# A change to a kernel

A Trainium2 kernel in Tile. Each change is traced through the code before it is run; then its result is given, and at the end why.

## The inputs

From the reference program:

~~~python
D_MODEL = 1024
BATCH = 1
SEQ = 256
DEPTH = 1
CHUNK = 64
HEAD_DIM = 64
N_HEADS_SB = 4
N_HEADS_CH = 8
CONV_CH = 256
CONV_WIDTH = 3
N_PREV_CHUNKS = 8
BAND = (N_PREV_CHUNKS + 1) * CHUNK
REL_CLIP = 128
Q_BLOCK = 128
D_SB = N_HEADS_SB * HEAD_DIM
D_CH = N_HEADS_CH * HEAD_DIM
D_MIX = D_SB + D_CH + CONV_CH
D_IN = 3 * D_SB + 3 * D_CH + 3 * CONV_CH
N_OUT_GROUPS = D_MIX // HEAD_DIM
D_FF = ((8 * D_MODEL // 3 + 255) // 256) * 256
EPS = 1e-6
GMLP_WIDTH = 768
GMLP_GROUPS = 4
GMLP_GROUP_DIM = GMLP_WIDTH // GMLP_GROUPS
GMLP_CHUNK = 128
HEADS_PER_GROUP = 4
DILATED_GROUPS = ((128, 1), (512, 4), (2048, 16))
N_ATTN_GROUPS = 3
N_ATTN_HEADS = N_ATTN_GROUPS * HEADS_PER_GROUP
ATTN_WIDTH = N_ATTN_HEADS * HEAD_DIM
ATTN_OUT_WIDTH = HEADS_PER_GROUP * HEAD_DIM
ATTN_BLOCK = 128
ROPE_THETA = 500000.0
ROT_DIM = HEAD_DIM // 4
N_BRANCHES = 2
IN_WIDTH = 2 * GMLP_WIDTH + 3 * ATTN_WIDTH + N_BRANCHES * D_MODEL
D_FF_2 = 2816
_drawn_inputs = setup_inputs
def setup_inputs(seed=0):
    out = dict(first_inputs(seed))
    for name, value in second_inputs(seed + 1).items():
        if name != "x":
            out[name + "_2"] = value
    return out
def setup_inputs(seed=0):
    import zlib
    import numpy as np
    out = dict(_drawn_inputs(seed))
    spreads = {}
    factors = {'q_norm_w': 4.219,
     'k_norm_w': 5.337,
     'out_norm_w': 3.388,
     'ffn_norm_w': 4.665,
     'mix_norm_g_2': 7.198,
     'gmlp_norm_g_2': 27.676,
     'ffn_norm_g_2': 16.537,
     'conv_b_2': 47.222,
     'final_norm_g_2': 8.111,
     'b_spatial_2': 3.419}
    for name, (base, spread) in spreads.items():
        noise = np.random.default_rng([zlib.crc32(name.encode()), seed]).standard_normal(out[name].shape)
        drawn = base * np.exp(spread * noise) if base else spread * noise
        out[name] = __import__('jax').numpy.asarray(drawn.astype(out[name].dtype))
    for name, factor in factors.items():
        out[name] = (out[name] * factor).astype(out[name].dtype)
    return out
~~~

## The kernel

This version passes the check below. Parts that the changes do not touch are left out, as marked.

~~~python
from contextlib import ExitStack
import numpy as np
import concourse.bass as bass
import concourse.tile as tile
from concourse import mybir
F32 = mybir.dt.float32
F32R = mybir.dt.float32r
BF16 = mybir.dt.bfloat16
I32 = mybir.dt.int32
AF = mybir.ActivationFunctionType
ALU = mybir.AluOpType
AX = mybir.AxisListType
P = 128
D = 1024
DFF = 2816
NSTEP = DFF // 256
EPS = 1e-6
BIG = 3.0e38
RING = 8
NRAW = 4
LEAD1 = 7
LEAD = 4
END_N = 8
END_LEAD = 2
FINE = 2
WARM = 9
CV_ENG = "pool"
BIAS_ENG = "pool"
START = {1: ("xT10",), 3: ("xT01",), 4: ("xT11",), 5: ("vec",), 6: ("X0",), 7: ("X1",), 8: ("W", "cst"), 9: ("rel",), 16: ("cw",)}
D_ISSUE, D_LAT, D_BYTE, T0 = 0.45, 1.4, 1 / 330e3, 0.7
BLOCKS = {n: 256 * i for i, n in enumerate(("qa", "ka", "va", "q0", "q1", "k0", "k1", "v0", "v1", "gb", "gc", "xc"))}
ORDER1 = [("q0", "q1"), ("k0", "k1"), ("v0", "v1"), ("qa", "ka"), ("gc", "xc"), ("gb", "va")]
Y_ROWS = (256, 512, 0, 768)
ORDER4 = [("qk", 0), ("qk", 1), ("qk", 2), ("v", 0), ("v", 1), ("z", 0), ("z", 1), ("z", 2),
          ("gB", 0), ("gB", 1), ("gA", 0), ("gA", 1), ("bB", 0), ("bB", 1), ("bA", 0), ("bA", 1)]
TWO_PI = 6.283185307179586
ALIGN = 512
V_ATTN, V_OUT, V_FFN, V_MIX, V_FFN2 = 0, 8, 16, 24, 32
V_QN, V_KN, V_BS, V_CW, V_CB = 40, 41, 42, 46, 112
V_N = 134
C_W, C_NEGT, C_SB, C_TRIL, C_DIL, C_INV = 0, 258, 386, 514, 642, 1410
C_N = 1418
TABLES = {
# ... lines 44 to 50 left out
LAT = {
# ... lines 52 to 55 left out
def by_half(chunks):
    count = {"bA": 3, "bB": 1}
    seq = [(n, c, u) for us in ((0, 1), (2, 3)) for n, c in chunks[:2] for u in us]
    return seq + [(n, c, u) for n, c in chunks[2:] for u in range(count.get(n, 4))]
SEQ1 = by_half([("in", c) for c in range(6)])
# ... lines 61 to 63 left out
def forward_seq(kind):
    seq = [("u", s, u) for us in ((0, 1), (2, 3)) for s in (0, 1) for u in us]
    for s in range(2, NSTEP):
        seq += [(kind, s, u) for u in range(4)] + [("d", s - 2, c) for c in range(2)]
    return seq + [("d", s, c) for c in range(2) for s in (NSTEP - 2, NSTEP - 1)]
SEQF = {"f1": forward_seq("m"), "f2": forward_seq("m")}
def plan():
    units = []
    cols = {"qk": 1536, "v": 3072, "gA": 3840, "gB": 4864}
    arrays = {"in": "w_in", "out": "w_out", "out2": "w_out_2", "bA": "w_branch_a_2", "bB": "w_branch_b_2"}
    def plain(seq):
        for name, c, u in seq:
            w = arrays.get(name, "w_in_2")
            n = 256 if (name, c) == ("v", 1) else 512
            if name == "in":
                parts = [(w, 256 * u, BLOCKS[b], 256) for b in ORDER1[c]]
            else:
                parts = [(w, Y_ROWS[u] if name == "out" else 256 * u, cols.get(name, 0) + 512 * c, n)]
            units.append(((name, c, u), n, parts))
    def forward(tag, gate, up, down):
        for kind, s, u in SEQF[tag]:
            if kind == "u":
                parts = [(w, 256 * u, c + 256 * s, 256) for w, c in (gate, up)]
            elif kind == "m":
                w, c = (gate, up)[u // 2]
                parts = [(w, 512 * (u % 2) + 256 * i, c + 256 * s, 256) for i in (0, 1)]
            else:
                parts = [(down, 256 * s, 512 * u, 512)]
            units.append(((tag + kind, s, u), 512, parts))
    plain(SEQ1)
    plain(SEQ2)
    forward("f1", ("w_gate", 0), ("w_up", 0), "w_down")
# ... lines 96 to 99 left out
PLAN = plan()
class Cell:
    def __init__(self, t=0.0):
        self.w = t
        self.r = t
        self.eng = None
        self.reng = None
class T:
    def __init__(self, ap, cell=None, slot=None):
        self.ap = ap
        self.cell = cell or Cell()
        self.slot = slot
    def __getitem__(self, idx):
        return T(self.ap[idx], self.cell)
    def part(self, idx):
        return T(self.ap[idx], Cell(self.cell.r))
    def f32(self):
        return T(self.ap.bitcast(F32), self.cell)
    def re(self, s, **kw):
        return T(self.ap.rearrange(s, **kw), self.cell)
    def bc(self, axis, shape):
        return T(self.ap.unsqueeze(axis).to_broadcast(shape), self.cell)
class Op:
    __slots__ = ("eng", "cost", "ins", "outs", "fn", "table", "nbytes")
    def __init__(self, eng, cost, ins, outs, fn, table=None, nbytes=0):
        self.eng, self.cost, self.fn, self.table, self.nbytes = eng, cost, fn, table, nbytes
        self.ins = [x.cell for x in ins if isinstance(x, T)]
        self.outs = [x.cell for x in outs if isinstance(x, T)]
def raw(x):
    return x.ap if isinstance(x, T) else x
def fsize(x):
    n = 1
    for s in list(raw(x).shape)[1:]:
        n *= s
    return n
class Kit:
    def __init__(self, nc, pool, psum):
        self.nc, self.pool, self.psum = nc, pool, psum
        self.clk = {e: T0 for e in ("pe", "act", "dve", "pool", "dma")}
        self.wire = 0.0
        self.streams = []
        self.groups = {}
        self.events = set()
        self.n = 0
        self.table = None
    def group(self, name, count, psum=False):
        self.groups[name] = [[f"{name}_{i}", True, 0.0, None, psum] for i in range(count)]
    def place(self, name, view):
        self.groups[name] = [[name, True, 0.0, None, view]]
    def get(self, name, shape, dtype=F32):
        g = self.groups[name]
        while True:
            free = [s for s in g if s[1]]
            if free:
                break
            yield None
        for s in free:
            if s[3] is not None:
                s[2] = max(s[2], s[3].w, s[3].r)
        s = min(free, key=lambda s: s[2])
        s[1] = False
        self.n += 1
        if isinstance(s[4], T):
            s[3] = Cell(s[2])
            return T(s[4].ap, s[3], s)
        pool = self.psum if s[4] else self.pool
        t = pool.tile(list(shape), dtype, tag=s[0], name=f"{s[0]}_{self.n}", bufs=1)
        s[3] = Cell(s[2])
        return T(t[tuple(slice(None) for _ in shape)], s[3], s)
    def two(self, name, shape):
        while sum(s[1] for s in self.groups[name]) < 2:
            yield None
        x = yield from self.get(name, shape)
        y = yield from self.get(name, shape)
        return x, y
    def free(self, t, *parts):
        for p in parts:
            t.slot[2] = max(t.slot[2], p.cell.w, p.cell.r)
        t.slot[1] = True
    def until(self, *names):
        while not all(n in self.events for n in names):
            yield None
    def done(self, *names):
        self.events.update(names)
    def spawn(self, prio, gen):
        self.streams.append([prio, gen, None])
    def mm(self, *items, also=(), more=0.0):
        cost, ins, outs = more, list(also), []
        for out, a, b, start, stop in items:
            n = fsize(b)
            dt = raw(b).dtype
            if dt == F32R:
                cost += 0.0135 + 0.4167e-3 * n
            elif dt == BF16:
                cost += 0.42e-3 * max(n, 64)
            elif raw(out).shape[0] == 64 or raw(a).shape[0] == 64:
                cost += 0.108 if n <= 128 else 2 * 0.422e-3 * n
            else:
                cost += 0.224 if n <= 128 else 4 * 0.422e-3 * n
            ins += [a, b]
            outs.append(out)
        def fn():
            for out, a, b, start, stop in items:
                self.nc.tensor.matmul(raw(out), raw(a), raw(b), start=start, stop=stop, skip_group_check=True)
        return Op("pe", cost, ins, outs, fn)
    def tr(self, ident, *items):
        def fn():
            for out, a in items:
                self.nc.tensor.transpose(raw(out), raw(a), raw(ident))
        return Op("pe", 0.108 * len(items), [a for _, a in items], [o for o, _ in items], fn)
    def act(self, out, in_, func=AF.Copy, scale=1.0, bias=None, accum=None):
        cost = 0.04 + 0.89e-3 * fsize(in_) + 0.09 * (isinstance(scale, T) + isinstance(bias, T) + (accum is not None))
        def fn():
            kw = {}
            if bias is not None:
                kw["bias"] = raw(bias)
            if accum is not None:
                kw["accum_out"] = raw(accum)
            self.nc.scalar.activation(raw(out), raw(in_), func, scale=raw(scale), **kw)
        return Op("act", cost, [in_, scale, bias], [out, accum], fn, TABLES.get(func))
    def _ew(self, eng, meth, cost, ins, outs, *a, **kw):
        e = self.nc.vector if eng == "dve" else self.nc.gpsimd
        def fn():
            getattr(e, meth)(*[raw(x) for x in a], **{k: raw(v) for k, v in kw.items()})
        return Op(eng, cost, ins, outs, fn)
    def cost(self, eng, n, scalar=None, pow=False):
        if pow:
            return 0.34 + 0.157 * n
        if eng == "pool":
            return 0.28 + 2.2e-3 * n
        return 0.065 + 1.05e-3 * n + 0.055 * isinstance(scalar, T)
    def tt(self, out, a, b, op, eng="dve"):
        return self._ew(eng, "tensor_tensor", self.cost(eng, fsize(out), pow=op == ALU.pow), [a, b], [out], out, a, b, op)
    def ts(self, out, a, s1, op0, s2=None, op1=None, eng="dve", fast=False):
        kw = {"op0": op0}
        if op1 is not None:
            kw["op1"] = op1
        return self._ew(eng, "tensor_scalar", self.cost(eng, fsize(out) // (1 + fast), s1), [a, s1, s2], [out], out, a, s1, s2, **kw)
    def stt(self, out, a, s, b, op0, op1, eng="dve"):
        return self._ew(eng, "scalar_tensor_tensor", self.cost(eng, fsize(out), s), [a, s, b], [out],
                        out, a, s, b, op0=op0, op1=op1)
    def copy(self, out, a, eng="dve"):
        return self._ew(eng, "tensor_copy", self.cost(eng, fsize(out)), [a], [out], out, a)
    def memset(self, out, v, eng="dve"):
        return self._ew(eng, "memset", self.cost(eng, fsize(out)), [], [out], out, v)
    def ttr(self, out, a, b, init, accum):
        return self._ew("dve", "tensor_tensor_reduce", self.cost("dve", fsize(out)), [a, b, init], [out, accum],
                        out=out, in0=a, in1=b, scale=-1.0, scalar=init, op0=ALU.add, op1=ALU.min, accum_out=accum)
    def sqsum(self, out, a, scale, init, accum):
        return self._ew("dve", "tensor_tensor_reduce", self.cost("dve", fsize(out)), [a, init], [out, accum],
                        out=out, in0=a, in1=a, scale=scale, scalar=init, op0=ALU.mult, op1=ALU.add, accum_out=accum)
    def red(self, out, a):
        return self._ew("dve", "tensor_reduce", self.cost("dve", fsize(a)), [a], [out], out, a, axis=AX.X, op=ALU.add)
    def recip(self, out, a):
        return self._ew("dve", "reciprocal", 0.07 + 8e-3 * fsize(a), [a], [out], out, a)
    def evac(self, out, a, scale=None):
        if self.clk["act"] < self.clk["dve"]:
            return self.act(out, a, AF.Copy, 1.0 if scale is None else scale)
        if scale is None:
            return self.copy(out, a)
        return self.ts(out, a, scale, ALU.mult)
    def dma(self, out, in_, eng="dma", nbytes=None):
        if nbytes is None:
            nbytes = 4
            for s in raw(out).shape:
                nbytes *= s
        def fn():
            (self.nc.scalar if eng == "act" else self.nc.sync).dma_start(raw(out), raw(in_))
        return Op(eng, D_ISSUE, [in_], [out], fn, nbytes=nbytes)
    def ready(self, op):
        t = self.clk[op.eng]
        for c in op.ins:
            t = max(t, c.w + LAT.get((c.eng, op.eng), 0.1))
        for c in op.outs:
            t = max(t, c.w + LAT.get((c.eng, op.eng), 0.1), c.r + (LAT.get((c.reng, op.eng), 0.1) if c.reng != op.eng else 0.0))
        if op.table is not None and op.table != self.table:
            t += 1.3
        return t
# ... lines 278 to 318 left out
def build(ctx, tc, a):
    nc = tc.nc
    pool = ctx.enter_context(tc.tile_pool(name="sb", bufs=1))
    psum = ctx.enter_context(tc.tile_pool(name="ps", bufs=1, space=bass.MemoryType.PSUM))
    dram = ctx.enter_context(tc.tile_pool(name="dr", bufs=1, space=bass.MemoryType.DRAM))
    ctx.enter_context(tc.manual_schedule())
    k = Kit(nc, pool, psum)
    TS = (0, 1)
# ... lines 327 to 336 left out
    def fixed(name, shape, dtype=F32):
        size = 2 if dtype == BF16 else 4
        n = int(np.prod(shape[1:]))
        full = -(-n * size // ALIGN) * ALIGN // size
        t = pool.tile([P, full], dtype, tag=name, name=name, bufs=1)
        v = t[:, 0:n]
        if len(shape) > 2:
            names = "abcde"[:len(shape) - 1]
            v = v.rearrange(f"p ({' '.join(names)}) -> p {' '.join(names)}", **dict(zip(names, shape[1:])))
        return T(v)
    X = [fixed(f"X{t}", [P, D]) for t in TS]
    XB = [fixed(f"xb{h}", [P, 2, 2, 4, P], F32R) for h in (0, 1)]
# ... lines 349 to 351 left out
    XH = [[X[t].part((slice(None), slice(512 * h, 512 * h + 512))) for h in (0, 1)] for t in TS]
    W = fixed("W", [P, P])
# ... lines 354 to 366 left out
    def stat(n):
        i = stat_n[0]
        stat_n[0] += n
        assert stat_n[0] <= 256
        return T(stats.ap[:, i:i + n])
    MMN, NUN, width, src_of = {}, {}, [], []
    at = 0
    for key, n, _ in PLAN:
# ... lines 375 to 380 left out
    NU = len(width)
# ... lines 382 to 388 left out
    def halves(tile_, p):
        return [tile_.part((slice(None), slice(i, i + 1))) for i in (0, 1)] if p < FINE else [tile_]
    def kpart(h, j):
        return h[j][:, 0] if len(h) == 2 else h[0][:, j]
    def load_stream():
        def first(*names):
            for n in names:
                if n == "vec":
                    yield k.dma(vec, a["vec"])
                    k.done("vec")
                elif n == "W":
                    yield k.dma(W, a["cst"][:, C_W + 2:C_W + P + 2])
                    k.done("x0")
                else:
                    k.done("go_" + n)
                    yield from k.until(n)
# ... lines 405 to 429 left out
    def lo_stream():
        for p in range(NU):
            while hi_n.get(p, 0) == 0:
                yield None
            w = yield from k.get("wlo", [P, 2, width[p]], F32R)
            wlo[p] = (w, halves(w, p))
            for i, d in enumerate(wlo[p][1]):
                while hi_n[p] <= i:
                    yield None
                yield k.tt(d, rawt[p][1][i], whi[p][1][i].f32(), ALU.subtract)
            k.free(rawt.pop(p)[0])
            lo_n[p] = 2
    def lead(p):
        if p < len(SEQ1) + len(SEQ2) + 8:
            return LEAD1
        return LEAD if p < NU - END_N else END_LEAD
    def use(t, key, xs, ps, start, stop, cols=None):
# ... lines 447 to 450 left out
        items = []
# ... lines 452 to 462 left out
        while p not in lo_n:
# ... lines 464 to 471 left out
        ps = [MMN[key][0] for key in keys]
# ... lines 473 to 486 left out
    def flat(x):
        return [x[0]] + x[1]
# ... lines 489 to 512 left out
    both = set()
    def rsqrt_of(ss, n, scale):
        yield k.ts(ss, ss, scale, ALU.mult, EPS, ALU.add, eng="pool")
        yield k.tt(ss, ss, half[:, :n], ALU.pow, eng="pool")
    def sum_sq(t, h, tag, ss):
        junk = yield from k.get("xw", [P, 512], BF16)
        yield k.act(junk, XH[t][h], AF.Square, accum=ss[h])
# ... lines 520 to 543 left out
    def split_T(t, h, src, pt, wcol, tag):
        x = yield from k.get(f"xh{h}_{t}", [P, 2, 4, P], F32R)
        pt[h] = (x, x.part((slice(None), 0)), x.part((slice(None), 1)))
        yield from split_into(src, pt[h][1], pt[h][2], wcol, f"{tag}{t}_{h}")
    def kx(pt, kt):
        return (pt[kt // 4][1][:, kt % 4], pt[kt // 4][2][:, kt % 4])
    def normed(t, h, pt, wcol, tag, ss, ps=None):
        if ps is not None:
            yield k.tt(XH[t][h], ps, XH[t][h], ALU.add)
            k.free(ps)
        k.spawn(0, sum_sq(t, h, tag, ss))
        yield from split_T(t, h, XH[t][h], pt, wcol + 4 * h, tag)
    def run_units(t, seq, pt, tag, fin, src=None):
        live = {}
        last = {(0 if u < 2 else 1): i for i, (name, c, u) in enumerate(seq) if name[0] != "b"}
        for i, (name, c, u) in enumerate(seq):
            key = (name, c)
            if key not in live:
                acc = yield from k.get(f"acc{t}", [P, MMN[(name, c, u)][1]])
                live[key] = [acc, 0]
            if name[0] == "b":
                xs = yield from src(name, c, u)
            else:
                if u < 2 and (t, tag) == (0, "n1"):
                    yield from k.until(f"px{t}{2 * u}", f"px{t}{2 * u + 1}")
                    xs = [PX[t][2 * u], PX[t][2 * u + 1]]
                else:
                    yield from k.until(f"{tag}{t}_{u // 2}")
                    xs = [kx(pt, 2 * u), kx(pt, 2 * u + 1)]
            ps, n = live[key]
            yield from use(t, (name, c, u), xs, ps, n == 0, n == NUN[key] - 1)
            live[key][1] += 1
            if i == last.get(u // 2) and name[0] != "b":
                k.free(*pt[u // 2])
            if n == NUN[key] - 1:
                fin(name, c, live.pop(key)[0])
    def group_norm(dst, src, g, sq, sc=None):
        ss = stat(g)
        yield k.act(sq, src, AF.Square)
        v3 = lambda x: x if len(x.ap.shape) == 3 else x.re("p (g d) -> p g d", d=64)
        yield k.red(ss, v3(sq))
        yield from rsqrt_of(ss, g, 1.0 / 64)
        yield k.tt(v3(dst), v3(src), ss.bc(2, [P, g, 64]), ALU.mult)
    S1 = [dict() for _ in TS]
    kTa, kTb = {}, {}
    def sb_attn(t):
# ... lines 590 to 611 left out
        for kt in range(t, -1, -1):
# ... lines 613 to 621 left out
            banks.append(b)
            sps.append(sp)
        parts = []
        for sp in sps:
# ... lines 626 to 629 left out
            yield k.tt(hl[1], sp, hl[0].f32(), ALU.subtract)
            parts.append(hl)
        for i, b in enumerate(banks):
            for n in (0, 1):
                if i == 1:
                    yield k.mm((b, negOr, parts[0][n], False, False))
                yield k.mm((b, negTr, parts[i][n], False, n == 1))
        for hl in parts:
            for x in hl:
                k.free(x)
        k.free(qT)
        for i, b in enumerate(banks):
            yield k.act(sps[i], b, AF.Exp)
            if i:
# ... lines 644 to 646 left out
        o = b.re("p a b -> p (a b)")[:, 0:256]
        items = []
        for h in range(4):
            for i, kt in enumerate(range(t, -1, -1)):
                items.append((o[:, 64 * h:64 * h + 64], sps[i][:, h], S1[kt]["va"][:, 64 * h:64 * h + 64],
                              h == 0 and i == 0, h == 3 and kt == 0))
        yield k.mm(*items)
        k.free(sps[0])
        if t:
# ... lines 656 to 664 left out
    def ch_attn(t):
        s1 = S1[t]
        if t == 0:
            kt_ = yield from k.get("kTb", [P, 4, 2 * P])
            kTb[0] = kt_
            kTb["p"] = [kt_.part((slice(None), slice(None), slice(P * i, P * i + P))) for i in TS]
        else:
            yield from k.until("kTb0")
        qT = yield from k.get(f"qTb{t}", [P, 4, P])
        for i in range(2):
            yield from k.until(f"p1{'qk'[i]}0{t}", f"p1{'qk'[i]}1{t}", "sbc")
            src = s1["qkb"][i]
            sq = yield from k.get("xw", [P, 512])
            yield from group_norm(src, src, 8, sq)
            k.free(sq)
            b = yield from k.get("work", [P, 4, P])
            yield k.tr(ident, *[(b[:, j], src[:, P * j:P * j + P]) for j in range(4)])
            yield k.evac(qT if i == 0 else kTb["p"][t], b, qk8[:, i:i + 1])
            k.free(b)
        k.free(s1["qkb_t"], *s1["qkb"])
        k.done(f"kTb{t}")
        yield from k.until("cA1", f"p1v0{t}", f"p1v1{t}")
        s1["chn"], s1["chg"] = 0, set()
        nh = 2 if t else 4
        nk = t + 1
        den = stat(8)
        for g in range(0, 8 // nh, 2):
            k.spawn(0, ch_scores(t, g, nh, nk, qT, den))
        while s1["chn"] < 8:
            yield None
        k.free(qT)
        k.done(f"chat{t}")
        if t:
            k.free(kTb[0])
            k.free(S1[0]["vb"])
            k.free(S1[1]["vb"])
            k.free(CA[0])
    def ch_scores(t, g, nh, nk, qT, den):
        bs = yield from k.two("work", [P, nh, nk, P])
        full = kTb[0]
        hs = [range(e, 8, 2) if nh == 4 else (2 * g + e, 2 * g + e + 2) for e in (0, 1)]
        items = []
        for i in range(nh):
            for e in (0, 1):
                h = hs[e][i]
                r = slice(64 * e, 64 * e + 64)
                items.append((bs[e][:, i].re("p a b -> p (a b)"), qT[r, h // 2],
                              T(full.ap[r, h // 2, 0:P * nk], kTb["p"][nk - 1].cell), i == 0, i == nh - 1))
        yield k.mm(*items)
        for e in (0, 1):
            k.spawn(0, ch_heads(t, g + e, list(hs[e]), nk, bs[e], T(den.ap[:, (g + e) * nh:(g + e) * nh + nh])))
    def ch_heads(t, g, heads, nk, b, den):
        s1 = S1[t]
        nh = len(heads)
        s = yield from k.get("s", [P, nh, nk, P])
        mn = stat(nh)
        mns = [T(mn.ap[:, i:i + 1]) for i in range(nh)]
        bias = CA[0]
        for i in range(nh):
            yield k.ttr(s[:, i].re("p a b -> p (a b)"), b[:, i].re("p a b -> p (a b)"),
                        bias[:, heads[i], 256 - P * nk:256], BIG, mns[i])
        for i in range(nh):
            yield k.act(s[:, i], s[:, i], AF.Exp, scale=-1.0, bias=mns[i], accum=den[:, i:i + 1])
        bt = b.re("p a k b -> p (a k) b")
        yield k.tr(ident, *[(b[:, i, kt], s[:, i, kt]) for i in range(nh) for kt in range(nk)])
        pt = yield from k.get("pt", [P, nh, nk, P])
        yield k.evac(pt, b)
        k.free(s)
        yield k.recip(den, den)
        o = b.re("p a k b -> p (a k b)")[:, 0:64 * nh]
        items = []
        for i in range(nh):
            h = heads[i]
            for kt in range(nk):
                items.append((o[:, 64 * i:64 * i + 64], pt[:, i, kt], S1[kt]["vb"][:, 64 * h:64 * h + 64],
                              i == 0 and kt == 0, i == nh - 1 and kt == nk - 1))
        yield k.mm(*items)
        k.free(pt)
        yc = s1["yc"][g]
        yield k.tt(yc, o.re("p (g d) -> p g d", d=64), den.bc(2, [P, nh, 64]), ALU.mult)
        k.free(b)
        sq = yield from k.get("xw", [P, nh, 64])
        yield from group_norm(yc, yc, nh, sq)
        k.free(sq)
        s1["chn"] += nh
        s1["chg"].add(g)
        if nh == 2 and {0, 1} <= s1["chg"] or s1["chn"] == 8:
            k.done(f"ych{t}a")
        if s1["chn"] == 8:
            k.done(f"ych{t}b")
    def cv_mix(t):
        s1 = S1[t]
        sh = s1["sh"]
        yield from k.until(f"p1xc{t}", "cB1")
        hc = s1["hc"]
        for j in (1, 2):
            yield k.dma(sh[j][j:112 + j], hc[0:112])
            yield k.dma(sh[j][112 + j:P], hc[112:P - j])
            if t == 0:
                yield k.dma(S1[1]["sh"][j][0:j], hc[P - j:P])
        w = [CB[0][:, 256 * j:256 * j + 256] for j in range(3)]
        k.done(f"carry{t}")
        acc = s1["gc"]
        yield k.tt(acc, hc, w[2], ALU.mult)
        if t:
            yield from k.until("carry0")
        for j in (1, 2):
            yield k.tt(sh[j], sh[j], w[2 - j], ALU.mult, eng=CV_ENG)
            yield k.tt(acc, acc, sh[j], ALU.add)
        if t:
            k.free(CB[0])
        k.free(s1["sh_t"], sh[1], sh[2])
        ycv = s1["y"][2]
        yield from k.until(f"p1gb{t}")
        yield k.tt(ycv, acc, s1["gb"], ALU.mult)
        k.free(s1["uvA"], s1["gb"], s1["gc"], s1["hc"])
        sq = yield from k.get("xw", [P, 256])
        yield from group_norm(ycv, ycv, 4, sq)
        k.free(sq)
        k.done(f"ycv{t}")
    S2 = [dict() for _ in TS]
    def rope(t, v, nh):
        x = v.re("p (h d) -> p h d", d=64)[:, :, 0:16]
        tmp = yield from k.get("xw", [P, 2, nh, 16])
        cs = trig[:, t, 0].bc(1, [P, nh, 16])
        sn = trig[:, t, 1].bc(1, [P, nh, 16])
        sw = T(x.ap.rearrange("p h (a b) -> p h a b", a=2)[:, :, ::-1, :], x.cell)
        yield k.tt(tmp[:, 0], x, cs, ALU.mult)
        yield k.tt(tmp[:, 1].re("p h (a b) -> p h a b", a=2), sw, sn.re("p h (a b) -> p h a b", a=2), ALU.mult)
        yield k.tt(x, tmp[:, 0], tmp[:, 1], ALU.add)
        k.free(tmp)
    def dil_attn(t):
        s2 = S2[t]
# ... lines 798 to 808 left out
        for c in range(3):
            yield from k.until(f"qk{t}{c}", "rope")
            src = s2["qk"][c]
            yield from rope(t, src, 8)
            b = yield from k.get("work", [P, 4, P])
            yield k.tr(ident, *[(b[:, j], src[:, P * j:P * j + P]) for j in range(4)])
            if c == 0:
# ... lines 816 to 832 left out
        for i in range(2):
            k.spawn(0, dil_pair(t, i))
        while s2["n"] < 2:
            yield None
        k.done(f"ybT{t}")
# ... lines 838 to 841 left out
            k.free(s2k["b"], *s2k["bp"])
            for i in TS:
                k.free(S2[i]["v0"])
                k.free(S2[i]["v1"])
    s2k = {}
    def q_of(t, h):
        r = slice(64 * (h % 2), 64 * (h % 2) + 64)
        p = h // 2
        s2 = S2[t]
        return s2["qa"][r, p] if p < 2 else s2["qb"][r, p - 2]
    def k_of(h, t, n):
        r = slice(64 * (h % 2), 64 * (h % 2) + 64)
        p = h // 2
        base, parts = (s2k["a"], s2k["ap"]) if p < 2 else (s2k["b"], s2k["bp"])
        q = p if p < 2 else p - 2
        return T(base.ap[r, q, 0:n * P], parts[t].cell)
    def v_of(t, h):
        s2 = S2[t]
        return s2["v0"][:, 64 * h:64 * h + 64] if h < 8 else s2["v1"][:, 64 * h - 512:64 * h - 448]
    def dil_scores(t, i, bs):
        nk = t + 1
        flat3 = lambda x: x.re("p a b -> p (a b)")
        out = []
        for e in (0, 1):
            s = yield from k.get("s", [P, 3 * nk, P])
            out.append((s, stat(1), stat(1)))
        masks = C2["dil"] if t == 0 else C2["dil2"]
        steps = [(0, 1, 2)] if t == 0 else [(0, 1), (2,)]
        for n, gs in enumerate(steps):
            o = nk * gs[0]
            yield k.mm(*[(flat3(bs[e][:, nk * g - o:nk * g - o + nk]), q_of(t, 4 * g + 2 * i + e),
                          k_of(4 * g + 2 * i + e, t, nk), g == gs[0], g == gs[-1]) for g in gs for e in (0, 1)])
            for e in (0, 1):
                s, m0, m1 = out[e]
                w = nk * len(gs)
                yield k.ttr(flat3(s[:, o:o + w]), flat3(bs[e][:, 0:w]), masks[:, P * o:P * (o + w)],
                            m0 if n else BIG, m1 if n else m0)
        for e in (0, 1):
            s, m0, m1 = out[e]
            k.spawn(0, dil_head(t, 2 * i + e, s, bs[e], m1 if len(steps) == 2 else m0))
    def dil_head(t, j, s, b, mn):
        s2 = S2[t]
        nk = t + 1
        den = stat(1)
        yield k.act(s, s, AF.Exp, scale=-1.0, bias=mn, accum=den)
        yield k.recip(den, den)
        yield k.ts(s, s, den, ALU.mult, fast=True)
        pt = yield from k.get("pt", [P, 3 * nk, P])
        lo = 0
        while lo < 3 * nk:
            n = min(4, 3 * nk - lo)
            yield k.tr(ident, *[(b[:, i], s[:, lo + i]) for i in range(n)])
            yield k.evac(pt[:, lo:lo + n], b[:, 0:n])
            lo += n
        k.free(s)
        k.free(b)
        s2["pt", j] = pt
    def dil_pair(t, i):
        s2 = S2[t]
        nk = t + 1
        while not sem["pair"]:
            yield None
        sem["pair"] -= 1
        bs = yield from k.two("work", [P, 4 if t else 3, P])
        yield from dil_scores(t, i, bs)
        while not all(("pt", j) in s2 for j in (2 * i, 2 * i + 1)):
            yield None
        b = yield from k.get("work", [P, P])
        items = []
        for g in range(3):
            for kt in range(nk):
                for e in (0, 1):
                    items.append((b[64 * e:64 * e + 64], v_of(kt, 4 * g + 2 * i + e), s2["pt", 2 * i + e][:, g * nk + kt],
                                  g == 0 and kt == 0, g == 2 and kt == nk - 1))
        yield k.mm(*items)
        for e in (0, 1):
            k.free(s2["pt", 2 * i + e])
        sem["pair"] += 1
        hh, ll = s2["ybp"]
        yield k.act(hh[:, i], b)
        yield k.tt(ll[:, i], b, hh[:, i].f32(), ALU.subtract)
        k.free(b)
        s2["n"] += 1
    sem = {"pair": 2}
    C2 = {}
    def gmlp(t):
        s2 = S2[t]
        yield from k.until(f"z{t}2", "cA2", "cB2")
        v = s2["gv"]
        ss = stat(1)
        junk = yield from k.get("xw", [P, 768], BF16)
        yield k.act(junk, v, AF.Square, accum=ss)
# ... lines 934 to 938 left out
        for i in range(2):
            b = yield from k.get("work", [P, 2, 192])
            yield k.mm(*[(b[:, j], C2["ws"][:, 2 * i + j], v[:, 192 * (2 * i + j):192 * (2 * i + j) + 192],
                          j == 0, j == 1) for j in range(2)])
            for j in range(2):
                g = 2 * i + j
                ug = u[:, 192 * g:192 * g + 192]
                yield k.stt(ug, b[:, j], vec[:, V_BS + g:V_BS + g + 1], ug, ALU.add, ALU.mult)
            k.free(b)
        k.free(v)
# ... lines 949 to 1018 left out
    def row_scale(sh, tag):
        b = yield from k.get("work", [P, 2, P])
        for t in TS:
            yield from k.until(f"{tag}{t}_r")
            w = yield from k.get("xw", [P, P])
            yield k.ts(w, ident, 0.0, ALU.mult, sh["ss"][t][1], ALU.add)
            yield k.tr(ident, (b[:, t], w))
            k.free(w)
        sh["rb"] = yield from k.get("s", [P, 2, P])
        yield k.copy(sh["rb"], b)
        k.free(b)
        k.done(f"{tag}rb")
    def summed(dst, banks, j):
        yield k.act(dst[:, j], banks[j][:, 256:512])
        yield k.tt(dst[:, j], banks[j][:, 0:256], dst[:, j], ALU.add)
        k.free(banks[j])
# ... lines 1035 to 1072 left out
    SH = {}
    def ffn(t, name, post, pt, ss, tag, fin):
# ... lines 1075 to 1077 left out
        for kind, s, u in SEQF[name]:
            if kind == "m":
# ... lines 1080 to 1096 left out
                if t == 0 and u == 1:
                    k.spawn(0, both_post(s, sh, name, tag))
                if t == 0 and u == 3:
                    k.done(f"{name}v_{s}")
            elif kind == "u":
                if (t, s, u) == (1, 1, 1):
                    k.done(f"{name}b1")
                if u == 0:
                    live[s] = yield from k.get("work" if s else f"acc{t}", [P, 512])
                yield from k.until(f"{tag}{t}_{u // 2}")
                yield from use(t, (name + "u", s, u), [kx(pt, 2 * u), kx(pt, 2 * u + 1)], live[s], u == 0, u == 3)
                if s == NSTEP - 1 and u % 2:
                    k.free(*pt[u // 2])
                if u == 3:
                    k.spawn(0, post(t, s, live.pop(s), ss, HT, name, tag))
            else:
                yield from k.until(f"{name}{t}_{s}")
                if u not in accs:
                    accs[u] = yield from k.get(f"acc{t}", [P, 512])
                if (t, name, u) == (1, "f2", 1) and s >= NSTEP - 2:
                    if s == NSTEP - 2:
                        yield from k.until(f"f21_{NSTEP - 1}")
                        xss = [[[x[:, j, P:2 * P] for x in sh["HT", i][1:]] for j in (0, 1)] for i in (s, s + 1)]
                        yield from use_split(1, [("f2d", i, 1) for i in (s, s + 1)], xss, lambda q, ps: fin(1 + q, ps))
                    continue
                one = s in HT
# ... lines 1123 to 1130 left out
                if u == 1:
                    sh["left"][s] = sh["left"].get(s, 0) + 1
                if u == 1 and (one or sh["left"][s] == 2):
                    k.free(hl, hh, ll)
                if s == NSTEP - 1:
                    fin(u, accs[u])
    CA, CB = {}, {}
    def evac_to(dst, ps, rs, *evs, func=None):
        if func is None:
            yield k.evac(dst, ps, rs)
        else:
            yield k.act(dst, ps, func, scale=rs)
        k.done(*evs)
    def pair():
        st = stat(2)
        return {}, [T(st.ap[:, i:i + 1]) for i in range(2)]
    def main(t):
        s1 = S1[t]
        pt, ss = pair()
        for h in (0, 1):
            k.spawn(0, first_half(t, h, pt, ss))
        k.spawn(0, first_rows(t, ss))
        y = yield from k.get(f"y{t}", [P, D])
        s1["y"] = [y.part((slice(None), slice(512, 768))), None, y.part((slice(None), slice(768, 1024)))]
        y8 = y[:, 0:512].re("p (g d) -> p g d", d=64)
        if t:
            s1["yc"] = [y8.part((slice(None), slice(4 * (g // 2) + g % 2, 4 * (g // 2) + g % 2 + 3, 2))) for g in range(4)]
        else:
            s1["yc"] = [y8.part((slice(None), slice(g, 8, 2))) for g in range(2)]
        s1["qka"] = yield from k.get(f"qka{t}", [P, 512])
        s1["va"] = yield from k.get(f"va{t}", [P, 256])
        s1["vb"] = yield from k.get(f"vb{t}", [P, 512])
        q = yield from k.get(f"qkb{t}", [P, 1024])
        s1["qkb_t"] = q
        s1["qkb"] = [q.part((slice(None), slice(512 * i, 512 * i + 512))) for i in range(2)]
        u = yield from k.get(f"uvA{t}", [P, 3, 256])
        s1["uvA"] = u
        s1["gb"], s1["gc"], s1["hc"] = [u.part((slice(None), i)) for i in range(3)]
        u = yield from k.get(f"uvB{t}", [P, 2, 256])
        s1["sh_t"] = u
        s1["sh"] = {j: u.part((slice(None), j - 1)) for j in (1, 2)}
        if t == 0:
            yield k.memset(s1["sh"][1][0:1], 0.0, "pool")
            yield k.memset(s1["sh"][2][0:2], 0.0, "pool")
        k.spawn(0, sb_attn(t))
        k.spawn(0, ch_attn(t))
        k.spawn(0, cv_mix(t))
        ss1 = ss
        yield from run_units(t, SEQ1, pt, "n1", lambda name, c, ps: k.spawn(0, p1_evac(t, c, ps, ss1)))
        py = {}
        for h in (0, 1):
            k.spawn(0, y_half(t, h, y, py))
        pt, ss = pair()
        fin = lambda tag, wcol, pt, ss: lambda h, ps: k.spawn(0, normed(t, h, pt, wcol, tag, ss, ps))
        f2 = fin("n2", V_FFN, pt, ss)
        yield from run_units(t, SEQ2, py, "yT", lambda name, c, ps: f2(c, ps))
        k.free(y, s1["y"][0], s1["y"][2], *s1["yc"])
        pt3, ss3 = pair()
        yield from ffn(t, "f1", ffn1_post, pt, ss, "n2", fin("n3", V_MIX, pt3, ss3))
        s2 = S2[t]
        k.spawn(0, dil_attn(t))
        k.spawn(0, gmlp(t))
        mg = yield from k.get(f"y{t}", [P, D])
        s2["mg"] = [mg.part((slice(None), slice(512 * h, 512 * h + 512))) for h in (0, 1)]
        def src(name, c, u):
            if name == "bB":
                yield from k.until(f"ybT{t}")
                hh, ll = s2["ybp"]
                return [(hh[:, j], ll[:, j]) for j in range(2)]
            yield from k.until(f"yaT{t}a" if u == 0 else f"yaT{t}b")
            part, o = (s2["yaTp"][0], 0) if u == 0 else (s2["yaTp"][1], 2 * u - 2)
            return [(part[0][:, o + j], part[1][:, o + j]) for j in range(2)]
        yield from run_units(t, SEQ4, pt3, "n3", lambda name, c, ps: k.spawn(0, p4_evac(t, name, c, ps, ss3)), src)
        k.free(s2["ybT"], *s2["ybp"])
        for i in range(2):
            k.free(s2["yaT"][i], *s2["yaTp"][i])
        pm = {}
        for h in (0, 1):
            k.spawn(0, m_half(t, h, s2["mg"][h], pm))
        pt, ss = pair()
        f4 = fin("n4", V_FFN2, pt, ss)
        yield from run_units(t, SEQ6, pm, "mT", lambda name, c, ps: f4(c, ps))
        k.free(mg, *s2["mg"])
        ss5 = pair()[1]
        xg = {}
        yield from ffn(t, "f2", ffn2_post, pt, ss, "n4", lambda h, ps: k.spawn(0, (last1 if t else last)(h, ps, ss5, xg)))
    PX = [{}, {}]
    def first_half(t, h, pt, ss):
        x = yield from k.get(f"xh{h}_{t}", [P, 2, 4, P], F32R)
        pt[h] = (x, x.part((slice(None), 0)), x.part((slice(None), 1)))
        if (t, h) == (0, 0):
            xs = yield from k.get("s", [P, 4 * P + 8])
            yield k.dma(xs, a["xT00"])
            k.done("x00")
            w8 = xs[:, 4 * P:4 * P + 8]
            yield from k.until("half")
            yield k.act(qk8[:, 0:1], half[:, 0:1])
            px = PX[t]
            for i in range(4):
                px[i] = [T(pt[h][n].ap[:, i], Cell()) for n in (1, 2)]
                k.spawn(0, first_part(i, px[i], xs[:, P * i:P * i + P], w8[:, i:i + 1]))
            yield from k.until(*[f"px{t}{i}" for i in range(4)])
            yield k.copy(wn1, w8, "pool")
            k.done("w8")
            for n in (1, 2):
                pt[h][n].cell.w = max(px[i][n - 1].cell.w for i in range(4))
                pt[h][n].cell.eng = "act" if n == 1 else "dve"
            k.free(xs)
        else:
# ... lines 1240 to 1247 left out
            k.free(xw)
        k.done(f"n1{t}_{h}")
    def first_part(i, px, src, sc):
        if i == 1:
            yield from k.until("h0")
        elif i == 3:
            yield from k.until("px2")
        yield k.act(px[0], src, AF.Copy, sc) if i < 2 else k.ts(px[0], src, sc, ALU.mult, eng="pool")
        k.done(f"px{i}")
        yield k.stt(px[1], src, sc, px[0].f32(), ALU.mult, ALU.subtract)
        k.done(f"px0{i}")
    def first_rows(t, ss):
        yield from k.until(f"go_X{t}")
        for i in (0, 1):
            yield k.dma(XH[t][i], a["x"][t, i])
            k.spawn(0, sum_sq(t, i, "n1", ss))
        k.done(f"X{t}")
    def last(h, ps, ss, xg):
        yield k.tt(XH[0][h], ps, XH[0][h], ALU.add)
        k.free(ps)
        k.spawn(0, sum_sq(0, h, "n5", ss))
        yield from k.until("cB3")
        if h == 0:
            xg[0] = yield from k.get("y0", [P, D])
        while 0 not in xg:
            yield None
        o = xg[0].part((slice(None), slice(512 * h, 512 * h + 512)))
# ... lines 1275 to 1278 left out
    def sum_early(ps):
        yield k.tt(XH[1][1], ps, XH[1][1], ALU.add)
        k.free(ps)
        k.done("early")
# ... lines 1283 to 1310 left out
    def out1(eng, o, c, r):
        if eng == "act":
            yield k.act(o, o, AF.Copy, r)
        else:
            yield k.ts(o, o, r, ALU.mult, fast=True)
        yield k.dma(a["out"][P:2 * P, c], o, "act" if eng == "act" else "dma", nbytes=P * 2048)
    def m_half(t, h, m, pt):
        yield from k.until(f"m{t}{h}")
        yield from split_T(t, h, m, pt, None, "mT")
    def y_half(t, h, y, pt):
        s1 = S1[t]
        yield from k.until(*([f"ych{t}a", f"ych{t}b"] if h == 0 else [f"ysb{t}", f"ycv{t}"]))
        c = Cell()
        parts = [s1["y"][0], s1["y"][2]] if h else s1["yc"]
        c.w = max(p.cell.w for p in parts)
        src = T(y.ap[:, 512 * h:512 * h + 512], c)
        yield from split_T(t, h, src, pt, V_OUT + 4 * h, "yT")
        parts[0].cell.r = max(parts[0].cell.r, c.r)
    def p1_evac(t, c, ps, ss):
        s1 = S1[t]
        yield from k.until(f"n1{t}_r")
        rs = ss[1]
        q, kk = s1["qkb"]
        dst = {"qa": s1["qka"][:, 0:256], "ka": s1["qka"][:, 256:512], "va": s1["va"], "q0": q[:, 0:256],
               "q1": q[:, 256:512], "k0": kk[:, 0:256], "k1": kk[:, 256:512], "v0": s1["vb"][:, 0:256],
               "v1": s1["vb"][:, 256:512], "gb": s1["gb"], "gc": s1["gc"]}
        pair = {("q0", "q1"): q, ("k0", "k1"): kk, ("v0", "v1"): s1["vb"], ("qa", "ka"): s1["qka"]}
        if ORDER1[c] in pair:
            yield k.evac(pair[ORDER1[c]], ps, rs)
        else:
            for i, b in enumerate(ORDER1[c]):
                src = ps[:, 256 * i:256 * i + 256]
                if b == "xc":
                    yield from k.until(f"p1gc{t}")
                    yield k.stt(s1["hc"], src, rs, s1["gc"], ALU.mult, ALU.mult)
                else:
                    yield k.evac(dst[b], src, rs)
                k.done(f"p1{b}{t}")
        for b in ORDER1[c]:
            k.done(f"p1{b}{t}")
        k.free(ps)
    def p4_evac(t, name, c, ps, ss):
        s2 = S2[t]
        yield from k.until(f"n3{t}_r")
        rs = ss[1]
        if name == "qk":
            if c == 0:
                d = yield from k.get(f"qka{t}", [P, 512])
                s2["qk_a"] = d
                s2["qk"] = [d, None, None]
            elif c == 1:
                q = yield from k.get(f"qkb{t}", [P, 1024])
                s2["qk_b"] = q
                for i in (1, 2):
                    s2["qk"][i] = q.part((slice(None), slice(512 * i - 512, 512 * i)))
                d = s2["qk"][1]
            else:
                while s2.get("qk_b") is None:
                    yield None
                d = s2["qk"][2]
            yield from evac_to(d, ps, rs, f"qk{t}{c}")
        elif name == "v":
            d = yield from k.get(f"vb{t}" if c == 0 else f"va{t}", [P, 512 if c == 0 else 256])
            s2[f"v{c}"] = d
            yield from evac_to(d, ps, rs, f"v{t}{c}")
        elif name == "z":
            if c == 0:
                s2["gu"] = yield from k.get(f"uvA{t}", [P, 768])
                yield from evac_to(s2["gu"][:, 0:512], ps, rs, f"z{t}0", func=AF.Gelu)
            elif c == 1:
                s2["gv"] = yield from k.get(f"uvB{t}", [P, 768])
                yield from k.until(f"z{t}0")
                yield k.act(s2["gu"][:, 512:768], ps[:, 0:256], AF.Gelu, scale=rs)
                yield from evac_to(s2["gv"][:, 0:256], ps[:, 256:512], rs, f"z{t}1", func=AF.Gelu)
            else:
                yield from k.until(f"z{t}1")
                yield from evac_to(s2["gv"][:, 256:768], ps, rs, f"z{t}2", func=AF.Gelu)
        elif name == "gB":
            yield from evac_to(s2["mg"][c], ps, rs, f"gB{t}{c}", func=AF.Sigmoid)
        elif name == "gA":
            yield from k.until(f"gv{t}" if c == 0 else f"gu{t}")
            s2[f"sA{c}"] = yield from k.get(f"uv{'BA'[c]}{t}", [P, 512])
            yield from evac_to(s2[f"sA{c}"], ps, rs, f"gA{t}{c}", func=AF.Sigmoid)
        elif name == "bB":
            yield from k.until(f"gB{t}{c}")
            yield k.tt(s2["mg"][c], ps, s2["mg"][c], ALU.mult)
            k.done(f"mB{t}{c}")
        else:
            yield from k.until(f"gA{t}{c}", f"mB{t}{c}")
            sA = s2[f"sA{c}"]
            yield k.tt(sA, ps, sA, ALU.mult)
            yield k.tt(s2["mg"][c], s2["mg"][c], sA, ALU.add)
            k.free(sA)
            k.done(f"m{t}{c}")
        k.free(ps)
# ... lines 1406 to 1463 left out
    def setup2():
# ... lines 1465 to 1470 left out
        et = dram.tile([8, 384], F32, name="relext")
        E = T(et[:, :])
# ... lines 1473 to 1504 left out
    def warm():
        z = yield from k.get("pt", [P, 512], BF16)
        yield k.memset(z, 0.0)
        b = yield from k.get("work", [P, 512])
        for i in range(WARM):
            yield k.mm((b, z[:, 0:P], z, True, True), more=0.21)
        k.free(b)
        k.free(z)
# ... lines 1513 to 1516 left out
    def hi_prio():
        return 0.5 if len(hi_n) - pos[0] < 3 else 4
    def lo_prio():
        return 0.5 if len(lo_n) - pos[0] < 3 else 4
# ... lines 1521 to 1542 left out
def kernel(**inputs):
# ... lines 1544 to 1548 left out
    for at, n in ((V_ATTN, "attn_norm_w"), (V_OUT, "out_norm_w"), (V_FFN, "ffn_norm_w"), (V_MIX, "mix_norm_g_2"),
                  (V_FFN2, "ffn_norm_g_2")):
        vec[:, at:at + 8] = col(v[n])
    vec[:, V_OUT:V_OUT + 8] = vec[:, [V_OUT + r // P + i for r in Y_ROWS for i in (0, 1)]]
    for at, n in ((V_QN, "q_norm_w"), (V_KN, "k_norm_w")):
# ... lines 1554 to 1578 left out
    for n, x in arrays.items():
        maps[f"in_{n}"] = np.ascontiguousarray(x)
        args[n] = nc.dram_tensor(f"in_{n}", x.shape, mybir.dt.from_np(x.dtype), kind="ExternalInput").ap()
    args["out"] = nc.dram_tensor("out_0", (256, D), F32, kind="ExternalOutput").ap()
# ... lines 1583 to 1587 left out
~~~

## The check

Each version is built for the chip and then run in the instruction-level simulator with its race detector on. The run must end, and the outputs must be finite and agree with the reference within bounds. A version can fail by a data race, a semaphore race, a deadlock, NaN or inf, wrong values, a read of memory that it has not written, or a refusal by the build. The simulator fills memory that was never written with NaN and refuses most reads of bytes that still belong to an earlier tile. Tile gives a tile its slot at its first write; tiles of one tag take their slots in the order in which the code first writes them, while other ready work may be reordered; a deadlock over slots is found when the kernel is built. The race detector takes semaphore waits and drains, with what follows from them, as order. Queue order serves between TensorE's matmuls and transposes, except in the row-tile case below; on another engine it does not order a compute instruction's write after an earlier compute instruction's read, whatever the distance. It also counts as data races, when nothing orders them, two engines on one PSUM bank and 32-partition quadrant, reads included; two matmuls from different row tiles of one tiling mode into one bank and quadrant; and two Pool instructions in which different Q7 cores both read or both write the same 16 partitions, the cores being counted from each operand's start partition. A wait on an engine's compute instruction covers its earlier compute instructions. Most reads of SBUF or PSUM bytes last written under another tensor's name are refused, padding included.

## Change 1, to the kernel above

~~~diff
--- before.py
+++ after.py
@@ -166,12 +166,13 @@
         t = pool.tile(list(shape), dtype, tag=s[0], name=f"{s[0]}_{self.n}", bufs=1)
         s[3] = Cell(s[2])
         return T(t[tuple(slice(None) for _ in shape)], s[3], s)
-    def two(self, name, shape):
-        while sum(s[1] for s in self.groups[name]) < 2:
+    def several(self, name, shape, n=2):
+        while sum(s[1] for s in self.groups[name]) < n:
             yield None
-        x = yield from self.get(name, shape)
-        y = yield from self.get(name, shape)
-        return x, y
+        r = []
+        for _ in range(n):
+            r.append((yield from self.get(name, shape)))
+        return r
     def free(self, t, *parts):
         for p in parts:
             t.slot[2] = max(t.slot[2], p.cell.w, p.cell.r)
@@ -700,7 +701,7 @@
             k.free(S1[1]["vb"])
             k.free(CA[0])
     def ch_scores(t, g, nh, nk, qT, den):
-        bs = yield from k.two("work", [P, nh, nk, P])
+        bs = yield from k.several("work", [P, nh, nk, P])
         full = kTb[0]
         hs = [range(e, 8, 2) if nh == 4 else (2 * g + e, 2 * g + e + 2) for e in (0, 1)]
         items = []
@@ -866,19 +867,26 @@
             s = yield from k.get("s", [P, 3 * nk, P])
             out.append((s, stat(1), stat(1)))
         masks = C2["dil"] if t == 0 else C2["dil2"]
-        steps = [(0, 1, 2)] if t == 0 else [(0, 1), (2,)]
-        for n, gs in enumerate(steps):
-            o = nk * gs[0]
-            yield k.mm(*[(flat3(bs[e][:, nk * g - o:nk * g - o + nk]), q_of(t, 4 * g + 2 * i + e),
-                          k_of(4 * g + 2 * i + e, t, nk), g == gs[0], g == gs[-1]) for g in gs for e in (0, 1)])
-            for e in (0, 1):
-                s, m0, m1 = out[e]
-                w = nk * len(gs)
-                yield k.ttr(flat3(s[:, o:o + w]), flat3(bs[e][:, 0:w]), masks[:, P * o:P * (o + w)],
-                            m0 if n else BIG, m1 if n else m0)
+        seq = [(0, 0), (1, 0), (0, 1), (1, 2), (0, 2), (1, 1)] if t else [(e, g) for g in range(3) for e in (0, 1)]
+        items, begun = [], set()
+        for e, g in seq:
+            b, o = (bs[2], 2 * e) if t and g == 2 else (bs[e], nk * g)
+            items.append((flat3(b[:, o:o + nk]), q_of(t, 4 * g + 2 * i + e), k_of(4 * g + 2 * i + e, t, nk),
+                          id(b) not in begun, False))
+            begun.add(id(b))
+        yield k.mm(*items)
         for e in (0, 1):
             s, m0, m1 = out[e]
-            k.spawn(0, dil_head(t, 2 * i + e, s, bs[e], m1 if len(steps) == 2 else m0))
+            w = 4 if t else 3
+            yield k.ttr(flat3(s[:, 0:w]), flat3(bs[e][:, 0:w]), masks[:, 0:P * w], BIG, m0)
+        for e in (0, 1) if t else ():
+            s, m0, m1 = out[e]
+            yield k.ttr(flat3(s[:, 4:6]), flat3(bs[2][:, 2 * e:2 * e + 2]), masks[:, 4 * P:6 * P], m0, m1)
+        if t:
+            k.free(bs[2])
+        for e in (0, 1):
+            s, m0, m1 = out[e]
+            k.spawn(0, dil_head(t, 2 * i + e, s, bs[e], m1 if t else m0))
     def dil_head(t, j, s, b, mn):
         s2 = S2[t]
         nk = t + 1
@@ -902,7 +910,7 @@
         while not sem["pair"]:
             yield None
         sem["pair"] -= 1
-        bs = yield from k.two("work", [P, 4 if t else 3, P])
+        bs = yield from k.several("work", [P, 4 if t else 3, P], 3 if t else 2)
         yield from dil_scores(t, i, bs)
         while not all(("pt", j) in s2 for j in (2 * i, 2 * i + 1)):
             yield None
~~~

### Trace

1. The hunks, in order.
- `Kit.two` becomes `several(name, shape, n=2)`: it waits for `n` free slots of a group, then calls `get` `n` times and returns a list.
- `ch_scores`: the call is renamed; still two `work` tiles `[P, nh, nk, P]`.
- `dil_scores`: the two steps for t=1 merge into one `k.mm` of six matmuls. Group g=2 of both heads goes to a third tile `bs[2]`, at blocks `2*e`. `start` is set on the first matmul per tile, `stop` is False everywhere. The `ttr` calls are regrouped, and `bs[2]` is freed for t=1.
- `dil_pair`: t=1 takes three `work` tiles `[P, 4, P]`, t=0 two of `[P, 3, P]`.

2. `several` with n=2. The wait condition and the two `get` calls match `two`. With free slots present, `get` does not yield, so the tiles are taken together. `ch_scores` only indexes `bs[e]`, which a list supports. Its instructions are unchanged.

3. Row tiles. `q_of` and `k_of` slice `r = slice(64 * (h % 2), 64 * (h % 2) + 64)` with h = 4g + 2i + e, so h % 2 = e. For e=0 both operands start at SBUF partition 0, for e=1 at partition 64, each 64 deep. The Trainium skill, "TensorE: Matmul & The Clock Gate", states that the row of the tile position follows the partition where `lhsT` and `rhs` start. So e=0 is row tile 0 and e=1 is row tile 64, both of K=64 and M=128: one tiling mode. The output covers 128 partitions, all four quadrants. `work` is read as PSUM because matmuls write it; the group declarations are left out. `[P, 4, P]` fp32 is 2048 bytes a partition, one whole bank.

4. t=0 by hand (nk=1). `seq` = (0,0),(1,0),(0,1),(1,1),(0,2),(1,2). This is the old order `for g in gs for e in (0, 1)`. Outputs are `bs[e][:, g:g+1]`; `start` is true at g=0 only. `bs[0]` gets row tile 0 alone and `bs[1]` row tile 64 alone. The `ttr` reads `bs[e][:, 0:3]`, `masks[:, 0:384]`, init `BIG`, into `m0`, as before. The loop `for e in (0, 1) if t else ()` is empty. `dil_head` receives `m0`. Only `stop` differs on this path.

5. t=1 by hand (nk=2), i=0:
- (0,0): `bs[0][:, 0:2]`, h=0, rows 0-63, start True.
- (1,0): `bs[1][:, 0:2]`, h=1, rows 64-127, start True.
- (0,1): `bs[0][:, 2:4]`, h=4, rows 0-63, start False.
- (1,2): `bs[2][:, 2:4]`, h=9, rows 64-127, start True.
- (0,2): `bs[2][:, 0:2]`, h=8, rows 0-63, start False.
- (1,1): `bs[1][:, 2:4]`, h=5, rows 64-127, start False.

For i=1 the heads are 2, 3, 6, 11, 10, 7 with the same rows. All six (e, g) pairs occur once, each with N=256 columns inside one bank.

6. Do two row tiles write one bank and quadrant? Items four and five both target `bs[2]`: columns 256-511 from row tile 64, then columns 0-255 from row tile 0, on partitions 0-127. The Trainium skill, "PSUM — Partial Sum Buffer", states that different row tiles may not access one bank at the same time, that software must synchronise them, and that disjoint addresses within a bank and quadrant still collide. What could order them? They are adjacent in `fn`: `for out, a, b, start, stop in items: self.nc.tensor.matmul(...)`, with no instruction between them. Their columns are disjoint. Tile gives two TensorE instructions queue order only, and the check does not accept queue order across row tiles.

Could an operand wait on item five cover item four? Such a wait would have to follow from item four's completion. Item five's inputs are the evacuated q and k transposes, produced without any dependence on this `k.mm`. `bs[2]`'s slot wait is met at its first write, item four. Nothing printed orders the pair. In the old code `bs[0]` held only e=0 and `bs[1]` only e=1 in both steps, so the pairing is new. `emit` and `run` are left out; the finding rests on the printed `mm`. This is a data race on the bank of `bs[2]`.

7. The written-bits. Item four's `start` clears the bits over the whole bank of `bs[2]` on four quadrants and sets columns 256-511. Item five, without `start`, finds columns 0-255 clear and overwrites. `begun.add(id(b))` keys on the `T` object in `bs`, stable over the loop. The same holds for g=1 in `bs[0]` and `bs[1]`. In program order the values are right.

8. `stop=False` throughout. The same PSUM page states that the last flag has no observable effect on the hardware. `mm` passes `skip_group_check=True`, which turns the group check off. The Trainium skill does not say how a read of an unclosed group is treated in simulation; a small risk of refusal remains, and it would already show at t=0.

9. The `ttr` reads for t=1. First: `s[:, 0:4]`, `bs[e][:, 0:4]`, `masks[:, 0:512]`, init `BIG`, into `m0`. Second: `s[:, 4:6]`, `bs[2][:, 2e:2e+2]`, `masks[:, 512:768]`, init `m0`, into `m1`. The old second step had o=4, w=2, mask `P*4:P*6`, which agrees. All blocks read were written in step 5. One PSUM input each, on VectorE, is legal. Both reads of `bs[2]` are on one engine, and Tile orders them after the matmuls into that tile. `m0` written and then read as a scalar is a tracked dependency on `stats`.

10. `k.free(bs[2])` follows both of its `ttr` yields. A later `get` makes a new tile with the same tag and `bufs=1`, whose first write waits for the release of the earlier tile. The removed second step took with it the wait of the g=2 matmuls on the first `ttr` reads; those matmuls no longer overwrite `bs[e]`, so that wait has nothing left to protect. `dil_head`'s transposes into `bs[e]` still depend on `s`, which comes from the `ttr`.

11. Slots. The count of `work` is left out, so no total can be formed. Can the three-slot wait stall? `several` takes all three or none, and holds nothing while waiting. A pair frees `bs[2]` in `dil_scores` and `bs[0]`, `bs[1]` in `dil_head` before its next `get("work", [P, P])`. `dil_scores` fetches two `s` tiles while holding banks, as it did before. Two tiles were already taken at once while other streams such as `gmlp` use `work`; a stall needs a group of fewer than three, which the printed lines neither show nor exclude. No new tag is added, so PSUM space does not grow.

12. Weighing. Indices, masks, flags and frees trace correctly. A slot stall or an objection to `stop=False` is possible only on unseen lines. The fault of step 6 is present on every schedule: `dil_pair(1, 0)` and `dil_pair(1, 1)` each issue two adjacent matmuls from row tiles 64 and 0 into the one bank of `bs[2]`, with queue order alone between them. The forecast is that the build succeeds and the race detector reports this PSUM bank conflict.

Verdict before the run: it fails with a data race (chance of passing: 7 in 100).

### Result

The version failed with a data race.

~~~text
PsumBankConflict: PSUM bank conflict (core 0): PE WRITE(work_0_680_3535) and the earlier PE WRITE(work_0_680_3535) both use PSUM bank 1, partitions 0-31, and nothing orders them: the earlier instruction is PE instruction #1856 and engine PE is only synchronized with PE instructions through #1818. PSUM collision: two Tensor Engine matmuls from different row tiles (stationary operands at SBUF partitions 64 and 0, tiling mode 64x128) write the same PSUM bank quadrant (partitions 0-127 and 0-127) without ordering. The PE array runs different row tiles of one tiling mode concurrently; on trn2 this is NRT error 1004 (PSUM_COLLISION) at 4 or more fp32 columns per matmul and silently wrong sums at 1-2 columns.
Prior Instruction I-3541 :  PE Matmult out=[dt.float32@work_0_680_3535_set+256:[[512, 128], [1, 256]]] in=[dt.float32@kTb_0_540_2878_set+66048:[[1024, 64], [1, 256]], dt.float32@qTb1_0_612_3209_set+33024:[[512, 64], [1, 128]]] start_tensor_calc=True stop_tensor_calc=False tile_size=(64, 128) tile_position=(64, 0) 
Current Instruction I-3542 :  PE Matmult out=[dt.float32@work_0_680_3535_set:[[512, 128], [1, 256]]] in=[dt.float32@kTb_0_540_2878_set+512:[[1024, 64], [1, 256]], dt.float32@qTb1_0_612_3209_set+256:[[512, 64], [1, 128]]] start_tensor_calc=False stop_tensor_calc=False tile_size=(64, 128) tile_position=(0, 0) 
~~~

## Trying a fix

Step 6 of the trace found this fault. I-3541 is item (1, 2), row tile 64, columns 256-511 of `work_0_680_3535`; I-3542 is item (0, 2), row tile 0, columns 0-255. Both use bank 1 unordered. A repair must put a completed wait between these writes.

~~~diff
--- before.py
+++ after.py
@@ -868,8 +868,8 @@
             out.append((s, stat(1), stat(1)))
         masks = C2["dil"] if t == 0 else C2["dil2"]
-        seq = [(0, 0), (1, 0), (0, 1), (1, 2), (0, 2), (1, 1)] if t else [(e, g) for g in range(3) for e in (0, 1)]
+        seq = [(0, 0), (1, 0), (0, 1), (1, 1), (0, 2)] if t else [(e, g) for g in range(3) for e in (0, 1)]
         items, begun = [], set()
         for e, g in seq:
-            b, o = (bs[2], 2 * e) if t and g == 2 else (bs[e], nk * g)
+            b, o = (bs[2], 0) if t and g == 2 else (bs[e], nk * g)
             items.append((flat3(b[:, o:o + nk]), q_of(t, 4 * g + 2 * i + e), k_of(4 * g + 2 * i + e, t, nk),
                           id(b) not in begun, False))
@@ -882,5 +882,7 @@
         for e in (0, 1) if t else ():
             s, m0, m1 = out[e]
-            yield k.ttr(flat3(s[:, 4:6]), flat3(bs[2][:, 2 * e:2 * e + 2]), masks[:, 4 * P:6 * P], m0, m1)
+            if e:
+                yield k.mm((flat3(bs[2][:, 0:2]), q_of(t, 9 + 2 * i), k_of(9 + 2 * i, t, nk), True, True))
+            yield k.ttr(flat3(s[:, 4:6]), flat3(bs[2][:, 0:2]), masks[:, 4 * P:6 * P], m0, m1)
         if t:
             k.free(bs[2])
~~~

Head e=1 now overwrites the same blocks of `bs[2]` only after the VectorE `ttr` has read head e=0 there, and that read waits for the row-tile-0 matmul. The semaphore chain orders both row tiles, and the third tile stays. No slot or `stat` is added. The open groups from `stop=False`, and schedule shifts over left-out lines, remain as risks, since the race may have hidden a later fault; both look small. Chance of passing: 85 in 100.

The patched version passed the check.

The run confirms that the fault is gone and that three `work` tiles suffice; the patched version was not run on a chip. It cures the fault. It gives up one part of the merge: the sixth matmul now waits until `bs[2]` has been read for e=0. "A repair must put a completed wait" is too narrow, because a separate bank for each row tile would also do. The printed code shows no other place to mend.

## Why change 1 failed

The rule, in the message and in the Trainium skill, "PSUM — Partial Sum Buffer": different row tiles of one tiling mode may not write one bank quadrant unordered, disjoint columns included. Before the change, each `bs[e]` held the score matmuls of one row tile only.

A chip would be harmed: at 256 fp32 columns per matmul, message and page both give error 1004 when the two overlap; not run on a chip.

The trace in hindsight. Step 6 decided it, with step 3's row tiles and step 5's table; these hold.

Step 3 inferred that `work` is PSUM, its declaration being left out; the message confirms it. Steps 6 and 11 rested partly on left-out lines (`emit`, `run`, the `work` count). Step 11 also says too much: `dil_pair` holds a permit of `sem["pair"]` while `several` waits, and `dil_scores` waits for `s` tiles while it holds banks, so a stall does not need a `work` group of fewer than three. The runs settle the doubt itself: the build took three tiles, and the patched version ran to the end with them. Step 8's doubt is settled too: the patched version sets `stop` only on the sixth matmul of t=1, leaves the other score groups of `dil_scores` open when they are read, and its outputs agree with the reference. The trace named no second fault, and the passing run shows none.

To carry over. When a change packs matmul outputs into a shared PSUM tile to save banks, list the start partition of each matmul's operands per tile. Two K=64 matmuls of one tiling mode from partitions 0 and 64 into one bank quadrant conflict under queue order alone, even on disjoint columns.
